# A change to a kernel

A Trainium2 kernel in Tile. Each change is traced through the code before it is run; then its result is given, and at the end why.

## The inputs

From the reference program:

~~~python
D_MODEL = 1024
BATCH = 1
SEQ = 2048
DEPTH = 1
CONV_WIDTH = D_MODEL
CONV_KERNEL = 31
HEAD_DIM = 64
N_Q_HEADS = 16
N_KV_HEADS = 4
GROUP = N_Q_HEADS // N_KV_HEADS
ATTN_WIDTH = N_Q_HEADS * HEAD_DIM
KV_WIDTH = N_KV_HEADS * HEAD_DIM
WINDOW = 128
BLOCK = 128
ROPE_THETA = 10000.0
RMS_EPS = 1e-5
LN_EPS = 1e-5
N_BRANCHES = 2
SECTION_WIDTHS = (
    2 * CONV_WIDTH,
    CONV_WIDTH,
    ATTN_WIDTH,
    KV_WIDTH,
    KV_WIDTH,
    ATTN_WIDTH,
    N_BRANCHES * D_MODEL,
)
SPLIT_POINTS = tuple(int(v) for v in np.cumsum(SECTION_WIDTHS)[:-1])
IN_WIDTH = sum(SECTION_WIDTHS)
kernel_name = "hybrid_conformer_conv_swa_sink_gated_block"
_drawn_inputs = setup_inputs
def setup_inputs(seed: int = 0) -> dict:
    key = jax.random.key(seed)
    ks = jax.random.split(key, 13)
    f32 = jnp.float32
    x = jax.random.normal(ks[0], (BATCH, SEQ, D_MODEL), f32)
    norm_g = 1.0 + 0.02 * jax.random.normal(ks[1], (DEPTH, D_MODEL), f32)
    w_in = jax.random.normal(ks[2], (DEPTH, D_MODEL, IN_WIDTH), f32) * D_MODEL ** -0.5
    conv_dw_w = jax.random.normal(ks[3], (DEPTH, CONV_KERNEL, CONV_WIDTH), f32) * CONV_KERNEL ** -0.5
    conv_dw_b = 0.02 * jax.random.normal(ks[4], (DEPTH, CONV_WIDTH), f32)
    conv_ln_g = 1.0 + 0.02 * jax.random.normal(ks[5], (DEPTH, CONV_WIDTH), f32)
    conv_ln_b = 0.02 * jax.random.normal(ks[6], (DEPTH, CONV_WIDTH), f32)
    w_conv_out = jax.random.normal(ks[7], (DEPTH, CONV_WIDTH, D_MODEL), f32) * CONV_WIDTH ** -0.5
    attn_sinks = 0.5 * jax.random.normal(ks[8], (DEPTH, N_Q_HEADS), f32)
    w_attn_out = jax.random.normal(ks[9], (DEPTH, ATTN_WIDTH, D_MODEL), f32) * ATTN_WIDTH ** -0.5
    w_out = jax.random.normal(ks[10], (DEPTH, D_MODEL, D_MODEL), f32) * D_MODEL ** -0.5
    final_norm_g = 1.0 + 0.02 * jax.random.normal(ks[11], (D_MODEL,), f32)
    return {"x": x, "norm_g": norm_g, "w_in": w_in, "conv_dw_w": conv_dw_w,
            "conv_dw_b": conv_dw_b, "conv_ln_g": conv_ln_g, "conv_ln_b": conv_ln_b,
            "w_conv_out": w_conv_out, "attn_sinks": attn_sinks, "w_attn_out": w_attn_out,
            "w_out": w_out, "final_norm_g": final_norm_g}
def setup_inputs(seed=0):
    import zlib
    import numpy as np
    out = dict(_drawn_inputs(seed))
    spreads = {}
    factors = {'norm_g': 8.0,
     'conv_dw_b': 25.215,
     'conv_ln_g': 108.55,
     'conv_ln_b': 106.38,
     'attn_sinks': 200.0,
     'final_norm_g': 22.616}
    for name, (base, spread) in spreads.items():
        noise = np.random.default_rng([zlib.crc32(name.encode()), seed]).standard_normal(out[name].shape)
        drawn = base * np.exp(spread * noise) if base else spread * noise
        out[name] = __import__('jax').numpy.asarray(drawn.astype(out[name].dtype))
    for name, factor in factors.items():
        out[name] = (out[name] * factor).astype(out[name].dtype)
    return out
~~~

## The kernel

This version passes the check below. Parts that the changes do not touch are left out, as marked.

~~~python
from collections import deque
from contextlib import ExitStack
import numpy as np
import concourse.bass as bass
import concourse.tile as tile
from concourse import mybir
from concourse._compat import with_exitstack
from concourse.masks import make_identity
F32 = mybir.dt.float32
F32R = mybir.dt.float32r
I32 = mybir.dt.int32
AF = mybir.ActivationFunctionType
ALU = mybir.AluOpType
AX = mybir.AxisListType
P = 128
S = 2048
D = 1024
KC = D // P
T = 1024
NSWEEP = S // T
NB = T // P
TH = 512
TAPS = 31
HALO = TAPS - 1
HD = 64
NH = 16
NKV = 4
GQ = NH // NKV
C_GLU_A, C_GLU_B, C_CGATE, C_Q, C_K, C_V, C_AGATE, C_MC, C_MA = (
    0, 1024, 2048, 3072, 4096, 4352, 4608, 5632, 6656)
QKV = GQ * HD + 2 * HD
EPS = 1e-5
# ... lines 33 to 40 stand in the diff
                 w_conv, sinks, w_attn, w_out, fin_g, cos_t, sin_t, out):
    nc = tc.nc
    pe, act, dve, pool = nc.tensor, nc.scalar, nc.vector, nc.gpsimd
    const = ctx.enter_context(tc.tile_pool(name="const", bufs=1))
    slots = ctx.enter_context(tc.tile_pool(name="slots", bufs=1))
    stage = ctx.enter_context(tc.tile_pool(name="stage", bufs=3))
    work = ctx.enter_context(tc.tile_pool(name="work", bufs=2))
    mm_ps = ctx.enter_context(tc.tile_pool(name="mm_ps", bufs=4, space=bass.MemoryType.PSUM))
    tp_ps = ctx.enter_context(tc.tile_pool(name="tp_ps", bufs=2, space=bass.MemoryType.PSUM))
    sc_ps = ctx.enter_context(tc.tile_pool(name="sc_ps", bufs=1, space=bass.MemoryType.PSUM))
    dram = ctx.enter_context(tc.tile_pool(name="dram", bufs=1, space=bass.MemoryType.DRAM))
    x2, out2 = x[0], out[0]
    win = w_in[0].rearrange("(k p) e -> p k e", p=P)
    wconv = w_conv[0].rearrange("(k p) e -> p k e", p=P)
    wattn = w_attn[0].rearrange("(k p) e -> p k e", p=P)
    wout = w_out[0].rearrange("(k p) e -> p k e", p=P)
    def f(ap):
        return ap.bitcast(F32)
    H = [f"h{i}" for i in range(16)]
    A = [f"a{i}" for i in range(16)]
    C = [f"c{i}" for i in range(8)]
    WIDE = set(C) | {"a14", "a15", "h14", "h15"}
    def slot(tag, shape, dt, name):
        n = int(np.prod(shape[1:]))
        full = HALO + T + 2 if tag in WIDE else 1024
        t = slots.tile([P, full], dt, tag=tag, name=name)
        v = t[:, 0:n]
        if len(shape) == 3:
            v = v.rearrange("p (a b) -> p a b", b=shape[2])
        elif len(shape) == 4:
            v = v.rearrange("p (a b c) -> p a b c", b=shape[2], c=shape[3])
        return v
    def t2k(name, dt=F32):
        return work.tile([P, TH], dt, tag="t2k", name=name, bufs=5)
    ident = const.tile([P, P], F32, name="ident")
    make_identity(nc, ident)
    ident_r = const.tile([P, P], F32R, name="ident_r")
    dve.tensor_copy(out=ident_r, in_=ident)
    ones = const.tile([P, P], F32, name="ones")
    dve.memset(ones, 1.0 / D)
    causal = const.tile([P, P], F32, name="causal")
    dve.memset(causal, 1.0)
    pool.affine_select(out=causal, in_=causal, pattern=[[-1, P]], compare_op=ALU.is_ge, fill=0.0,
                       base=0, channel_multiplier=1)
    causal_i = causal.bitcast(I32).unsqueeze(1).broadcast_to([P, GQ, P])
# ... lines 86 to 92 stand in the diff
    for i, r in enumerate((norm_g, conv_b, ln_g, ln_b)):
        nc.sync.dma_start(out=rows[TAPS + i:TAPS + i + 1], in_=r)
    par = const.tile([P, KC, NR], F32, name="par")
    tp = tp_ps.tile([P, 512], F32, tag="tp", name="tp_par")
    for k in range(KC):
        pe.transpose(out=tp[:, k * NR:(k + 1) * NR], in_=rows[0:NR, k * P:(k + 1) * P],
                     identity=ident[0:NR, 0:NR])
    dve.tensor_copy(out=par, in_=tp[:, 0:KC * NR].rearrange("p (k r) -> p k r", r=NR))
    def tap(c, j):
        return par[:, c, j:j + 1]
    g_norm = par[:, :, TAPS:TAPS + 1]
# ... lines 104 to 109 left out
    glu_halo = const.tile([P, KC, HALO], F32, name="glu_halo")
    dve.memset(glu_halo, 0.0)
    spill = {n: dram.tile([NSWEEP * KC, P, T], F32, name=f"d_{n}")
             for n in ("att", "ag", "cg", "ma", "mc")}
    d_kh = dram.tile([NKV, P, 2 * P], F32, name="d_kh")
    d_vh = dram.tile([NKV, P, 2 * HD], F32, name="d_vh")
    class Line:
# ... lines 117 to 126 stand in the diff
                    self.bg_t += self.every
                    continue
                if not self.bg:
                    self.bg_t = max(self.bg_t, self.t)
                due = [c for c in self.late if c[0] <= self.t]
                for c in due:
                    if c[2]():
                        self.late.remove(c)
                        self.step(c[1], c[2])
                        break
                else:
                    return
        def step(self, chain, ok):
            got = next(chain, None)
            if got is not None:
                self.t += got[0]
# ... lines 143 to 149 stand in the diff
            self.finish_bg()
            while self.late:
# ... lines 152 to 165 stand in the diff
    def load_w(src, name):
        parts = []
        for kh in range(2):
            raw = stage.tile([P, 4, P], F32, tag="raw", name=f"raw_{name}{kh}")
            nc.sync.dma_start(out=raw, in_=src[:, 4 * kh:4 * kh + 4, :])
            hi = stage.tile([P, 4, P], F32R, tag="whi", name=f"whi_{name}{kh}")
            lo = stage.tile([P, 4, P], F32R, tag="wlo", name=f"wlo_{name}{kh}")
            act.copy(hi, raw)
            split_lo(lo, raw, hi, pool)
            parts.append((hi, lo))
        return lambda k: (parts[k // 4][0][:, k % 4, :], parts[k // 4][1][:, k % 4, :])
    def project(src, rhs, name, evac):
        got = {}
        def prefetch():
            got["w"] = load_w(src, name)
        def blocks():
            for half in range(2):
                ps = mm_ps.tile([P, TH], F32, tag="mm", name=f"mm_{name}{half}")
                for k in range(KC):
                    whi, wlo = got["w"](k)
                    r = rhs(k, half)
                    for i, (a, b) in enumerate(((whi, r[:, 0, :]), (whi, r[:, 1, :]), (wlo, r[:, 0, :]))):
                        pe.matmul(out=ps, lhsT=a, rhs=b, start=(k == 0 and i == 0),
                                  stop=(k == KC - 1 and i == 2))
                    if k == KC - 1:
                        evac(half, ps)
                    yield 3 * MM_US
        return prefetch, blocks
# ... lines 194 to 196 left out
    def make_tiles(tags, half, name):
        return [slot(tags[half * 8 + k], [P, 2, TH], F32R, f"{name}{half}_{k}") for k in range(KC)]
    def build_h(s, b, tiles):
        r0 = s * T + b * P
        xt, ss = [], work.tile([P, 2], F32, tag="ss", name=f"ss{s}_{b}")
        for i in range(2):
            xh = stage.tile([P, TH], F32, tag="raw", name=f"x{s}_{b}_{i}")
            nc.sync.dma_start(out=xh, in_=x2[r0:r0 + P, i * TH:(i + 1) * TH])
            act.activation(out=t2k(f"sq{s}_{b}_{i}"), in_=xh, func=AF.Square,
                           accum_out=ss[:, i:i + 1])
            xt.append(xh)
        rs = work.tile([P, 2], F32, tag="rs", name=f"rs{s}_{b}")
        dve.tensor_tensor(out=rs[:, 0:1], in0=ss[:, 0:1], in1=ss[:, 1:2], op=ALU.add)
        act.activation(out=rs[:, 1:2], in_=rs[:, 0:1], func=AF.Sqrt, bias=eps, scale=1.0 / D)
        dve.reciprocal(out=rs[:, 0:1], in_=rs[:, 1:2])
        for i in range(2):
            dve.tensor_scalar(out=xt[i], in0=xt[i], scalar1=rs[:, 0:1], scalar2=None, op0=ALU.mult)
        yield 0.0, 8.0
        for i in range(2):
            tp = tp_ps.tile([P, 4, P], F32, tag="tp", name=f"tpx{s}_{b}_{i}")
            for j in range(4):
                pe.transpose(out=tp[:, j, :], in_=xt[i][:, j * P:(j + 1) * P], identity=ident)
            hs = t2k(f"hs{s}_{b}_{i}").rearrange("p (a b) -> p a b", b=P)
            dve.tensor_tensor(out=hs, in0=tp, in1=g_norm[:, 4 * i:4 * i + 4, :].broadcast_to([P, 4, P]),
                              op=ALU.mult)
            c0 = (b % 4) * P
            for j in range(4):
                dst = tiles[4 * i + j]
                act.copy(dst[:, 0, c0:c0 + P], hs[:, j, :])
                split_lo(dst[:, 1, c0:c0 + P], hs[:, j, :], dst[:, 0, c0:c0 + P], dve)
            yield 0.44, (1.0 if i == 0 else 0.0)
# ... lines 228 to 239 stand in the diff
        glu, cv = {}, {}
        csum = work.tile([P, T], F32, tag="ln0", name=f"csum{s}", bufs=1)
        def conv_ops(c):
            ops = []
            def first():
                cv[c] = slot(C[c], [P, T], F32, f"cv{s}_{c}")
                dve.tensor_scalar(out=cv[c], in0=glu[c][:, 0:T], scalar1=tap(c, 0), scalar2=cbias(c),
                                  op0=ALU.mult, op1=ALU.add)
            def nxt(j):
                dve.scalar_tensor_tensor(out=cv[c], in0=glu[c][:, j:j + T], scalar=tap(c, j),
                                         in1=cv[c], op0=ALU.mult, op1=ALU.add)
                if j == TAPS - 1:
                    if c == 0:
                        pool.tensor_copy(out=csum, in_=cv[c])
                    else:
                        pool.tensor_tensor(out=csum, in0=csum, in1=cv[c], op=ALU.add)
            ops.append(first)
            for j in range(1, TAPS):
                ops.append(lambda j=j: nxt(j))
            return ops
        def glu_items(c):
            def ev_b(half, ps):
                if half == 0:
                    glu[c] = slot(glu_slot[c], [P, HALO + T], F32, f"glu{s}_{c}")
                    pool.tensor_copy(out=glu[c][:, 0:HALO], in_=glu_halo[:, c, :])
                o = HALO + half * TH
                act.activation(out=glu[c][:, o:o + TH], in_=ps, func=AF.Sigmoid)
            def ev_a(half, ps):
                g = glu[c][:, HALO + half * TH:HALO + (half + 1) * TH]
                dve.tensor_tensor(out=g, in0=ps, in1=g, op=ALU.mult)
                if half == 1:
                    if s + 1 < NSWEEP:
                        pool.tensor_copy(out=glu_halo[:, c, :], in_=glu[c][:, T:T + HALO])
                    line.bg.extend(conv_ops(c))
            return [project(win[:, :, C_GLU_B + c * P:C_GLU_B + (c + 1) * P], h_rhs, f"gb{s}_{c}", ev_b),
                    project(win[:, :, C_GLU_A + c * P:C_GLU_A + (c + 1) * P], h_rhs, f"ga{s}_{c}", ev_a)]
        def gate_item(kind, col, func, e):
            def ev(half, ps):
                g = t2k(f"{kind}{s}_{e}_{half}")
                act.activation(out=g, in_=ps, func=func)
                nc.sync.dma_start(out=spill[kind][s * KC + e, :, half * TH:(half + 1) * TH], in_=g)
            return project(win[:, :, col + e * P:col + (e + 1) * P], h_rhs, f"{kind}{s}_{e}", ev)
        def load_gate(kind, e, half):
            g = t2k(f"l{kind}{s}_{e}_{half}")
            nc.sync.dma_start(out=g, in_=spill[kind][s * KC + e, :, half * TH:(half + 1) * TH])
# ... lines 285 to 307 stand in the diff
            def prefetch():
                blk = s * NB + b
                cs = work.tile([P, 2, HD], F32, tag="cs", name=f"cs{s}_{g}_{b}", bufs=3)
                nc.sync.dma_start(out=cs[:, 0, :], in_=cos_t[blk * P:(blk + 1) * P, :])
                nc.sync.dma_start(out=cs[:, 1, :], in_=sin_t[blk * P:(blk + 1) * P, :])
                got["cs"] = cs
            def blocks():
                ps = mm_ps.tile([P, TH], F32, tag="mm", name=f"qkv{s}_{g}_{b}")
                c0 = (b % 4) * P
                for k in range(KC):
                    hk = hT[b // 4][k]
                    whi, wlo = wq[g][k]
                    for i, (a, w) in enumerate(((hk[:, 0], whi), (hk[:, 0], wlo), (hk[:, 1], whi))):
                        pe.matmul(out=ps[:, 0:QKV], lhsT=a[:, c0:c0 + P], rhs=w,
                                  start=(k == 0 and i == 0), stop=(k == KC - 1 and i == 2))
                    if k == KC - 1:
                        n = g * NB + b
                        done[n] = 0
                        line.start(attention(g, b, got["cs"], ps),
                                   lambda: n == 0 or done[n - 1] > min(done[n] + 1, 4))
                    yield 3 * MM_US * QKV / TH
            return prefetch, blocks
        def attention(g, b, cs, ps):
            u = f"{s}_{g}_{b}"
            n = g * NB + b
            blk = s * NB + b
            cur = b % 2
            first = blk == 0
            nqk = GQ + 1
            pv = ps[:, 0:nqk * HD].rearrange("p (h d) -> p h d", d=HD)
            ra = t2k(f"ra{u}")[:, 0:nqk * HD].rearrange("p (h d) -> p h d", d=HD)
# ... lines 339 to 348 stand in the diff
            act.copy(v[:, 0, :], vps)
            split_lo(v[:, 1, :], vps, v[:, 0, :], dve)
            pool.tensor_tensor(out=ra, in0=ra, in1=rb, op=ALU.add)
            sq = slot(AT[8 + cur], [P, 1024], F32R, f"sq{u}")
            qhl = sq[:, 0:512].rearrange("p (h a d) -> p h a d", a=2, d=HD)
            khl = sq[:, 512:768].rearrange("p (a r d) -> p a r d", a=2, d=HD)
            kr = ra[:, GQ:GQ + 1, :].broadcast_to([P, 2, HD])
            act.copy(qhl[:, :, 0, :], ra[:, 0:GQ, :])
            act.copy(khl[:, 0], kr)
            split_lo(qhl[:, :, 1, :], ra[:, 0:GQ, :], qhl[:, :, 0, :], dve)
            split_lo(khl[:, 1], kr, khl[:, 0], dve)
            done[n] = 1
            yield 0.0, LAT[0]
            if b == 0:
                kt[g] = work.tile([P, 2, 2, P], F32R, tag="kT", name=f"kT{s}_{g}", bufs=1)
                if s > 0:
                    nc.sync.dma_start(out=f(kt[g][:, :, 1, :]), in_=d_kh[g].rearrange("p (a b) -> p a b", b=P))
            tq = tp_ps.tile([P, GQ, P], F32R, tag="tp", name=f"tq{u}")
            for h in range(GQ):
                pe.transpose(out=tq[:, h, :], in_=sq[:, h * P:(h + 1) * P], identity=ident_r)
            tk = tp_ps.tile([P, GQ, P], F32R, tag="tp", name=f"tk{u}")
# ... lines 370 to 375 left out
            if b == NB - 1 and s + 1 < NSWEEP:
                nc.sync.dma_start(out=d_kh[g].rearrange("p (a b) -> p a b", b=P), in_=f(kT[:, :, cur, :]))
                nc.sync.dma_start(out=d_vh[g].rearrange("p (a b) -> p a b", b=HD), in_=f(v))
            done[n] = 2
            yield 0.34, LAT[1]
            sc = sc_ps.tile([P, GQ, 2, P], F32, tag="sc", name=f"sc{u}")
            for h in range(GQ):
                for j in range(2):
                    if first:
# ... lines 385 to 388 left out
            ss = slot(AT[10 + cur], [P, 1024], F32, f"ss{u}")
            sb = ss[:, 0:512].rearrange("p (h q) -> p h q", q=P)
            oT = ss[:, 512:768].rearrange("p (a q) -> p a q", q=P)
            if first:
                pool.memset(sb, NEG)
            else:
                act.copy(sb, sc[:, :, 1 - cur, :])
# ... lines 396 to 406 stand in the diff
                               bias=ngm[:, h:h + 1], accum_out=den[:, h:h + 1])
            dve.tensor_tensor(out=den, in0=den, in1=es, op=ALU.add)
            dve.reciprocal(out=rinv, in_=den)
            pool.tensor_tensor(out=sb, in0=sb, in1=rinv.unsqueeze(2).broadcast_to([P, GQ, P]), op=ALU.mult)
            done[n] = 3
            yield 0.87, LAT[2]
            if b == 0 and s > 0:
                vt[(g, -1)] = work.tile([P, 2, HD], F32R, tag="vn", name=f"vnh{s}_{g}", bufs=4)
                nc.sync.dma_start(out=f(vt[(g, -1)]), in_=d_vh[g].rearrange("p (a b) -> p a b", b=HD))
            tpp = tp_ps.tile([P, GQ, P], F32, tag="tp", name=f"tpp{u}")
            for h in range(GQ):
                pe.transpose(out=tpp[:, h, :], in_=sb[:, h, :], identity=ident)
            pt = slot(AT[12], [P, 2, GQ, P], F32R, f"pt{u}")
            act.copy(pt[:, 0], tpp)
            split_lo(pt[:, 1], tpp, pt[:, 0], dve)
            if first:
                seq = [(v, pt)]
            else:
                pc = slot(AT[13], [P, 2, GQ, P], F32R, f"pc{u}")
                for i in range(2):
                    pool.affine_select(out=pc[:, i], in_=f(pt[:, i]), pattern=[[0, GQ], [1, P]],
                                       compare_op=ALU.is_ge, fill=0.0, base=0, channel_multiplier=-1)
                    pool.affine_select(out=pt[:, i], in_=f(pt[:, i]), pattern=[[0, GQ], [-1, P]],
                                       compare_op=ALU.is_gt, fill=0.0, base=0, channel_multiplier=1)
                seq = [(v, pc), (vt[(g, b - 1)], pt)]
            done[n] = 4
            yield 0.44, LAT[3]
            ov = tp_ps.tile([P, GQ, P], F32, tag="tp", name=f"ov{u}")
            nm = 2 * len(seq)
# ... lines 436 to 447 stand in the diff
                in_=oT)
            done[n] = 6
            yield nm * MM_US, 0.0
        gates = [gate_item("ag", C_AGATE, AF.Silu, e) for e in range(KC)]
# ... lines 452 to 471 stand in the diff
            for half in range(2):
                pe.matmul(out=st[:, half * TH:(half + 1) * TH], lhsT=ones,
                          rhs=src[:, half * TH:(half + 1) * TH], start=True, stop=True)
            ln[key] = st
        def ln_center(c):
            dve.tensor_tensor(out=cv[c], in0=cv[c], in1=ln["mu"], op=ALU.subtract)
            if c == 0:
                ln["v"] = work.tile([P, T], F32, tag="ln0", name=f"vsum{s}", bufs=1)
            for half in range(2):
                hs = slice(half * TH, (half + 1) * TH)
                if c == 0:
                    act.activation(out=ln["v"][:, hs], in_=cv[c][:, hs], func=AF.Square)
                else:
                    q = t2k(f"sq{s}_{c}_{half}")
                    act.activation(out=q, in_=cv[c][:, hs], func=AF.Square)
                    pool.tensor_tensor(out=ln["v"][:, hs], in0=ln["v"][:, hs], in1=q, op=ALU.add)
        def ln_rstd():
            ln_stats(ln["v"], "var")
            r = work.tile([P, T], F32, tag="ln0", name=f"rstd{s}", bufs=1)
            act.activation(out=r, in_=ln["var"], func=AF.Sqrt, bias=eps)
            dve.reciprocal(out=r, in_=r)
            ln["r"] = r
        def ln_apply(c):
            dve.tensor_tensor(out=cv[c], in0=cv[c], in1=ln["r"], op=ALU.mult)
            act.activation(out=cv[c], in_=cv[c], func=AF.Silu, scale=lng(c), bias=lnb(c))
        def ln_chain():
            yield 0.0, 8.0
            ln_stats(csum, "mu")
            line.bg.extend([lambda c=c: ln_center(c) for c in range(KC)])
            line.bg.append(lambda: line.start(ln_chain2()))
            yield 1.7, 0.0
        def ln_chain2():
            yield 0.0, 8.0
            ln_rstd()
            line.bg.extend([lambda c=c: ln_apply(c) for c in range(KC)])
            yield 1.7, 0.0
        aT, uT = [], []
        def gated(dst, kind, e, half, other):
            g = load_gate(kind, e, half)
            dve.tensor_tensor(out=g, in0=g, in1=other(), op=ALU.mult)
            put_split(dst, g, dve)
        u_ops = [lambda e=e, h=h: gated(uT[h][e], "cg", e, h, lambda: cv[e][:, h * TH:(h + 1) * TH])
# ... lines 514 to 536 stand in the diff
                if not mT:
                    mT.extend(make_tiles(AT, h, f"mT{s}_") for h in range(2))
                g = load_gate("mc", e, half)
                dve.tensor_tensor(out=g, in0=ps, in1=g, op=ALU.mult)
                pool.tensor_tensor(out=g, in0=g, in1=mp[e][:, half * TH:(half + 1) * TH], op=ALU.add)
# ... lines 542 to 560 stand in the diff
            nc.sync.dma_start(out=raw, in_=wout[:, k, n * TH:(n + 1) * TH])
            w = slot(C[k], [P, 2, TH], F32R, f"wo{s}_{n}_{k}")
            act.copy(w[:, 0, :], raw)
            split_lo(w[:, 1, :], raw, w[:, 0, :], dve)
            wo[(n, k)] = w
        def finish_block(n, b, ps):
            r0 = s * T + b * P
            ns = slice(n * TH, (n + 1) * TH)
            dve.tensor_tensor(out=y[b][:, ns], in0=ps, in1=y[b][:, ns], op=ALU.add)
            act.activation(out=t2k(f"ysq{s}_{n}_{b}"), in_=y[b][:, ns], func=AF.Square,
                           accum_out=yss[b][:, n:n + 1])
            if n == 0:
                return
            rs = work.tile([P, 2], F32, tag="rs", name=f"yrs{s}_{b}")
            dve.tensor_tensor(out=rs[:, 0:1], in0=yss[b][:, 0:1], in1=yss[b][:, 1:2], op=ALU.add)
            act.activation(out=rs[:, 1:2], in_=rs[:, 0:1], func=AF.Sqrt, bias=eps, scale=1.0 / D)
            dve.reciprocal(out=rs[:, 0:1], in_=rs[:, 1:2])
            for i in range(2):
                iv = slice(i * TH, (i + 1) * TH)
# ... lines 580 to 594 stand in the diff
                    m, w = mT[b // 4][k], wo[(n, k)]
                    for i, (a, r) in enumerate(((m[:, 0], w[:, 0]), (m[:, 0], w[:, 1]), (m[:, 1], w[:, 0]))):
                        pe.matmul(out=ps, lhsT=a[:, c0:c0 + P], rhs=r, start=(k == 0 and i == 0),
# ... lines 598 to 613 stand in the diff
    inv = (10000.0 ** (-np.arange(0, HD, 2, dtype=np.float32) / np.float32(HD)).astype(np.float64))
    inv = inv.astype(np.float32)
    ang = (np.arange(S, dtype=np.float32)[:, None] * inv[None, :]).astype(np.float32)
    c = np.cos(ang.astype(np.float64)).astype(np.float32)
    n = np.sin(ang.astype(np.float64)).astype(np.float32)
    return np.ascontiguousarray(np.concatenate([c, c], 1)), np.ascontiguousarray(np.concatenate([-n, n], 1))
def kernel(**inputs):
    import concourse.bacc as _bacc
    from concourse.bass_utils import run_bass_kernel_spmd as _run
# ... lines 623 to 626 left out
    for name, a in given:
        arrays[f"in_{name}_dram"] = a
        args.append(nc.dram_tensor(f"in_{name}_dram", a.shape, F32, kind="ExternalInput").ap())
    args.append(nc.dram_tensor("out_0_dram", (1, S, D), F32, kind="ExternalOutput").ap())
# ... lines 631 to 635 left out
~~~

## The check

Each version is built for the chip and then run in the instruction-level simulator with its race detector on. The run must end, and the outputs must be finite and agree with the reference within bounds. A version can fail by a data race, a semaphore race, a deadlock, NaN or inf, wrong values, a read of memory that it has not written, or a refusal by the build. The simulator fills memory that was never written with NaN and refuses most reads of bytes that still belong to an earlier tile. Tile gives a tile its slot at its first write; tiles of one tag take their slots in the order in which the code first writes them, while other ready work may be reordered; a deadlock over slots is found when the kernel is built.

## Change 1, to the kernel above

~~~diff
--- before.py
+++ after.py
@@ -33,8 +33,9 @@
 NEG = -1e30
 MM_US = 0.216
 G_EVERY = 3
+G_FIRST = 3
 CONV_EVERY = 2.2
-LAT = (5.0, 2.5, 7.0, 6.0)
+LAT = (8.0, 5.0, 15.0, 8.0)
 SCALE = HD ** -0.5
 @with_exitstack
 def hybrid_block(ctx: ExitStack, tc: tile.TileContext, x, norm_g, w_in, conv_w, conv_b, ln_g, ln_b,
@@ -86,7 +87,9 @@
     eps = const.tile([P, 1], F32, name="eps")
     dve.memset(eps, EPS)
     sink_bc = const.tile([P, NH], F32, name="sink_bc")
+    nsink = const.tile([P, NH], F32, name="nsink")
     nc.sync.dma_start(out=sink_bc, in_=sinks.partition_broadcast(P).rearrange("p o h -> p (o h)"))
+    dve.tensor_scalar(out=nsink, in0=sink_bc, scalar1=-1.0, scalar2=None, op0=ALU.mult)
     NR = TAPS + 4
     rows = slot(A[0], [P, D], F32, "rows")
     nc.sync.dma_start(out=rows[0:TAPS], in_=conv_w[0])
@@ -117,10 +120,13 @@
         t = 0.0
         late = []
         bg = deque()
+        soon = deque()
         bg_t = 0.0
         every = 2.0
         def spend(self, us):
             self.t += us
+            if self.soon:
+                self.soon.popleft()()
             while True:
                 if self.bg and self.bg_t <= self.t:
                     self.bg.popleft()()
@@ -143,7 +149,7 @@
                 self.late.append((self.t + got[1], chain, ok))
         def start(self, chain, ok=lambda: True):
             self.step(chain, ok)
-        def finish_bg(self, upto=None):
+        def finish_bg(self):
             while self.bg:
                 self.bg.popleft()()
         def finish(self):
@@ -152,14 +158,16 @@
                 self.t = max(self.t, min(c[0] for c in self.late))
                 self.spend(0.1)
         def run(self, items):
-            items = list(items)
-            if items:
-                items[0][0]()
-            for i, (_, blocks) in enumerate(items):
-                if i + 1 < len(items):
-                    items[i + 1][0]()
-                for us in blocks():
-                    self.spend(us)
+            held = None
+            for item in items:
+                item[0]()
+                if held is not None:
+                    for us in held[1]():
+                        self.spend(us)
+                held = item
+            for us in held[1]():
+                self.spend(us)
+            self.finish()
     line = Line()
     def split_lo(out_, full, hi, eng):
         eng.tensor_tensor(out=out_, in0=full, in1=f(hi), op=ALU.subtract)
@@ -228,12 +236,40 @@
     h_tags = [H, H[8:16] + A[0:8]]
     a_tags = [A, H[0:8] + A[8:16]]
     ht = [make_tiles(h_tags[0], h, "hT0_") for h in range(2)]
-    for b in range(NB):
-        for _ in build_h(0, b, ht[b // 4]):
-            pass
-    for s in range(NSWEEP):
+    def build_h_first(half):
+        xs = []
+        ss = work.tile([P, 2, 4], F32, tag="ss0", name=f"ssf{half}")
+        for j in range(4):
+            r0 = (4 * half + j) * P
+            xt = slot(A[8 + 4 * half + j], [P, D], F32, f"xf{half}_{j}")
+            nc.sync.dma_start(out=xt, in_=x2[r0:r0 + P, :])
+            sq = slot(C[j], [P, D], F32, f"sqf{half}_{j}")
+            act.activation(out=sq, in_=xt, func=AF.Square, accum_out=ss[:, 0, j:j + 1])
+            act.activation(out=ss[:, 1, j:j + 1], in_=ss[:, 0, j:j + 1], func=AF.Sqrt, bias=eps,
+                           scale=1.0 / D)
+            dve.reciprocal(out=ss[:, 0, j:j + 1], in_=ss[:, 1, j:j + 1])
+            dve.tensor_scalar(out=xt, in0=xt, scalar1=ss[:, 0, j:j + 1], scalar2=None, op0=ALU.mult)
+            xs.append(xt)
+        yield 0.0, 6.0
+        for k in range(KC):
+            tp = tp_ps.tile([P, 4, P], F32, tag="tp", name=f"tpf{half}_{k}")
+            for j in range(4):
+                pe.transpose(out=tp[:, j, :], in_=xs[j][:, k * P:(k + 1) * P], identity=ident)
+            d = ht[half][k].rearrange("p a (j t) -> p a j t", t=P)
+            act.activation(out=d[:, 0], in_=tp, func=AF.Copy, scale=g_norm[:, k, :])
+            dve.scalar_tensor_tensor(out=d[:, 1], in0=tp, scalar=g_norm[:, k, :], in1=f(d[:, 0]),
+                                     op0=ALU.mult, op1=ALU.subtract)
+            yield 0.44, 0.8
+    def program():
+        for s in range(NSWEEP):
+            yield from sweep(s)
+    def sweep(s):
         AT, HT = a_tags[s], h_tags[s]
-        hT = ht
+        if s == 0:
+            for _ in build_h_first(0):
+                pass
+            line.start(build_h_first(1))
+        hT = list(ht)
         def h_rhs(k, half):
             return hT[half][k]
         glu_slot = [C[7], C[6], C[5], C[4], AT[14], AT[15], C[7], AT[14]]
@@ -285,23 +321,24 @@
             return g
         wq, kt, vt = {}, {}, {}
         def load_qkv(g):
-            tiles = []
-            for kp in range(4):
-                hi = slot(AT[kp], [P, 2, QKV], F32R, f"wqh{s}_{g}_{kp}")
-                lo = slot(AT[4 + kp], [P, 2, QKV], F32R, f"wql{s}_{g}_{kp}")
-                for j in range(2):
-                    k = 2 * kp + j
-                    raw = stage.tile([P, QKV], F32, tag="raw", name=f"rawq{s}_{g}_{k}")
-                    nc.sync.dma_start(out=raw[:, 0:GQ * HD],
-                                      in_=win[:, k, C_Q + g * GQ * HD:C_Q + (g + 1) * GQ * HD])
-                    nc.sync.dma_start(out=raw[:, GQ * HD:GQ * HD + HD],
-                                      in_=win[:, k, C_K + g * HD:C_K + (g + 1) * HD])
-                    nc.sync.dma_start(out=raw[:, GQ * HD + HD:QKV],
-                                      in_=win[:, k, C_V + g * HD:C_V + (g + 1) * HD])
-                    act.copy(hi[:, j, :], raw)
-                    split_lo(lo[:, j, :], raw, hi[:, j, :], pool)
-                    tiles.append((hi[:, j, :], lo[:, j, :]))
-            wq[g] = tiles
+            tiles, wq[g] = {}, []
+            def load(k):
+                kp, j = divmod(k, 2)
+                if j == 0:
+                    tiles["hi"] = slot(AT[2 * kp], [P, 2, QKV], F32R, f"wqh{s}_{g}_{kp}")
+                    tiles["lo"] = slot(AT[2 * kp + 1], [P, 2, QKV], F32R, f"wql{s}_{g}_{kp}")
+                hi, lo = tiles["hi"][:, j, :], tiles["lo"][:, j, :]
+                raw = stage.tile([P, QKV], F32, tag="raw", name=f"rawq{s}_{g}_{k}")
+                nc.sync.dma_start(out=raw[:, 0:GQ * HD],
+                                  in_=win[:, k, C_Q + g * GQ * HD:C_Q + (g + 1) * GQ * HD])
+                nc.sync.dma_start(out=raw[:, GQ * HD:GQ * HD + HD],
+                                  in_=win[:, k, C_K + g * HD:C_K + (g + 1) * HD])
+                nc.sync.dma_start(out=raw[:, GQ * HD + HD:QKV],
+                                  in_=win[:, k, C_V + g * HD:C_V + (g + 1) * HD])
+                act.copy(hi, raw)
+                split_lo(lo, raw, hi, pool)
+                wq[g].append((hi, lo))
+            return [lambda k=k: load(k) for k in range(KC)]
         done = {}
         def unit_item(g, b):
             got = {}
@@ -339,10 +376,10 @@
             rb = t2k(f"rb{u}")[:, 0:nqk * HD].rearrange("p (h d) -> p h d", d=HD)
             hh = HD // 2
             dve.tensor_tensor(out=ra, in0=pv, in1=cs[:, 0:1, :].broadcast_to([P, nqk, HD]), op=ALU.mult)
-            dve.tensor_tensor(out=rb[:, :, 0:hh], in0=pv[:, :, hh:HD],
-                              in1=cs[:, 1:2, 0:hh].broadcast_to([P, nqk, hh]), op=ALU.mult)
-            dve.tensor_tensor(out=rb[:, :, hh:HD], in0=pv[:, :, 0:hh],
-                              in1=cs[:, 1:2, hh:HD].broadcast_to([P, nqk, hh]), op=ALU.mult)
+            pw = pv.rearrange("p h (a d) -> p h a d", d=hh)
+            dve.tensor_tensor(out=rb.rearrange("p h (a d) -> p h a d", d=hh), in0=pw[:, :, ::-1, :],
+                              in1=cs[:, 1:2, :].rearrange("p o (a d) -> p o a d", d=hh).broadcast_to(
+                                  [P, nqk, 2, hh]), op=ALU.mult)
             v = work.tile([P, 2, HD], F32R, tag="vn", name=f"vn{u}", bufs=4)
             vt[(g, b)] = v
             vps = ps[:, nqk * HD:QKV]
@@ -396,11 +433,11 @@
             dve.copy_predicated(out=sb, mask=causal_i, data=sc[:, :, cur, :])
             st = work.tile([P, 6, GQ], F32, tag="st", name=f"st{u}")
             mx, ngm, es, den, rinv, dlt = (st[:, i, :] for i in range(6))
-            sk = sink_bc[:, g * GQ:(g + 1) * GQ]
-            dve.tensor_reduce(out=mx, in_=sb, axis=AX.X, op=ALU.max)
-            dve.scalar_tensor_tensor(out=mx, in0=mx, scalar=SCALE, in1=sk, op0=ALU.mult, op1=ALU.max)
-            dve.tensor_scalar(out=ngm, in0=mx, scalar1=-1.0, scalar2=None, op0=ALU.mult)
-            dve.tensor_tensor(out=dlt, in0=sk, in1=mx, op=ALU.subtract)
+            hd = slice(g * GQ, (g + 1) * GQ)
+            dve.tensor_reduce(out=mx, in_=sb, axis=AX.X, op=ALU.max, negate=True)
+            dve.scalar_tensor_tensor(out=ngm, in0=mx, scalar=SCALE, in1=nsink[:, hd], op0=ALU.mult,
+                                     op1=ALU.min)
+            dve.tensor_tensor(out=dlt, in0=sink_bc[:, hd], in1=ngm, op=ALU.add)
             act.activation(out=es, in_=dlt, func=AF.Exp)
             for h in range(GQ):
                 act.activation(out=sb[:, h, :], in_=sb[:, h, :], func=AF.Exp, scale=SCALE,
@@ -436,12 +473,10 @@
             for i in range(nm):
                 vv, pp = seq[i // 2]
                 pe.matmul(out=ov, lhsT=vv, rhs=pp[:, i % 2], start=(i == 0), stop=(i == nm - 1))
-            for i in range(2):
-                lo_, hi_ = slice(0, HD), slice(HD, P)
-                for par_h, own, other in ((0, lo_, hi_), (1, hi_, lo_)):
-                    act.copy(oT[own, i, :], ov[other, 2 * i + par_h, :])
-                    dve.tensor_tensor(out=oT[own, i, :], in0=ov[own, 2 * i + par_h, :], in1=oT[own, i, :],
-                                      op=ALU.add)
+            ovp = ov.rearrange("p (i r) q -> p i r q", r=2)
+            for r, own, other in ((0, slice(0, HD), slice(HD, P)), (1, slice(HD, P), slice(0, HD))):
+                act.copy(oT[own], ovp[other, :, r, :])
+                dve.tensor_tensor(out=oT[own], in0=ovp[own, :, r, :], in1=oT[own], op=ALU.add)
             nc.sync.dma_start(
                 out=spill["att"][s * KC + 2 * g:s * KC + 2 * g + 2, :, b * P:(b + 1) * P].rearrange(
                     "c p q -> p c q"),
@@ -452,20 +487,24 @@
         gates += [gate_item("cg", C_CGATE, AF.Silu, e) for e in range(KC)]
         gates += [gate_item("ma", C_MA, AF.Sigmoid, e) for e in range(KC)]
         gates += [gate_item("mc", C_MC, AF.Sigmoid, e) for e in range(KC)]
-        items = []
+        line.every = CONV_EVERY
         nglu = 0
-        line.every = CONV_EVERY
         for i in range(NKV * NB):
             g, b = divmod(i, NB)
             if b == 0:
-                items.append((lambda g=g: load_qkv(g), lambda: ()))
-            if i % G_EVERY == 0 and nglu < KC:
-                items += glu_items(nglu)
+                todo = load_qkv(g)
+                if i == 0 and s == 0:
+                    for load in todo:
+                        load()
+                else:
+                    line.soon.extend(todo)
+                    yield gates.pop(0)
+            yield unit_item(g, b)
+            if i >= G_EVERY * nglu + G_FIRST and nglu < KC:
+                yield from glu_items(nglu)
                 nglu += 1
-            else:
-                items.append(gates.pop(0))
-            items.append(unit_item(g, b))
-        line.run(items)
+            elif i > 2:
+                yield gates.pop(0)
         ln = {}
         def ln_stats(src, key):
             st = sc_ps.tile([P, T], F32, tag="sc", name=f"ln{key}{s}")
@@ -514,23 +553,34 @@
                  for h in range(2) for e in range(KC)]
         a_ops = [lambda e=e, h=h: gated(aT[h][e], "ag", e, h, lambda: load_gate("att", e, h))
                  for h in range(2) for e in range(KC)]
-        def start_tail():
-            line.finish()
+        def tail_chain():
             aT.extend(make_tiles(AT, h, f"aT{s}_") for h in range(2))
             line.every = 2.0
+            line.bg.extend(a_ops)
             line.start(ln_chain())
-            line.bg.extend(a_ops)
+            return
+            yield
+        def start_tail():
+            line.late.append((line.t, tail_chain(), lambda: done[NKV * NB - 1] == 6 and not line.bg))
         def start_u():
             uT.extend(make_tiles(HT, h, f"uT{s}_") for h in range(2))
             line.bg.extend(u_ops)
         mp = {}
-        def ya_item(e):
+        def ya_item(e, first):
             def ev(half, ps):
                 if half == 0:
                     mp[e] = slot(C[e], [P, T], F32, f"mp{s}_{e}")
                 g = load_gate("ma", e, half)
                 dve.tensor_tensor(out=mp[e][:, half * TH:(half + 1) * TH], in0=ps, in1=g, op=ALU.mult)
-            return project(wattn[:, :, e * P:(e + 1) * P], lambda k, half: aT[half][k], f"ya{s}_{e}", ev)
+            prefetch, blocks = project(wattn[:, :, e * P:(e + 1) * P], lambda k, half: aT[half][k],
+                                       f"ya{s}_{e}", ev)
+            if not first:
+                return prefetch, blocks
+            def first_blocks():
+                line.finish()
+                start_u()
+                yield from blocks()
+            return prefetch, first_blocks
         mT = []
         def yc_item(e):
             def ev(half, ps):
@@ -542,19 +592,19 @@
                 put_split(mT[half][e], g, dve)
             return project(wconv[:, :, e * P:(e + 1) * P], lambda k, half: uT[half][k], f"yc{s}_{e}", ev)
         start_tail()
-        line.run(gates)
-        line.finish()
-        start_u()
-        line.run([ya_item(e) for e in range(KC)])
-        line.finish()
-        line.run([yc_item(e) for e in range(KC)])
+        yield from gates
+        yield ya_item(0, True)
+        for e in range(1, KC):
+            yield ya_item(e, False)
+        for e in range(KC):
+            yield yc_item(e)
         gb = [stage.tile([P, TH], F32, tag=t, name=f"gb{s}_{i}") for i, t in enumerate(("whi", "wlo"))]
         for i in range(2):
             nc.sync.dma_start(out=gb[i], in_=fin_g[i * TH:(i + 1) * TH].partition_broadcast(P))
         y, yss = {}, {}
         nxt_h = s + 1 < NSWEEP
         if nxt_h:
-            ht = [make_tiles(h_tags[s + 1], 0, f"hT{s + 1}_"), None]
+            ht[:] = [make_tiles(h_tags[s + 1], 0, f"hT{s + 1}_"), None]
         wo = {}
         def load_wo(n, k):
             raw = stage.tile([P, TH], F32, tag="raw", name=f"rawo{s}_{n}_{k}")
@@ -580,15 +630,14 @@
                 dve.scalar_tensor_tensor(out=y[b][:, iv], in0=y[b][:, iv], scalar=rs[:, 0:1],
                                          in1=gb[i], op0=ALU.mult, op1=ALU.mult)
             nc.sync.dma_start(out=out2[r0:r0 + P, :], in_=y[b])
-        for k in range(KC):
-            load_wo(0, k)
-        for n in range(2):
-            for b in range(NB):
-                r0 = s * T + b * P
+        def out_item(n, b):
+            r0 = s * T + b * P
+            def prefetch():
                 if n == 0:
                     y[b] = slot(HT[b], [P, T], F32, f"y{s}_{b}")
                     nc.sync.dma_start(out=y[b], in_=x2[r0:r0 + P, :])
                     yss[b] = work.tile([P, 2], F32, tag="yss", name=f"yss{s}_{b}", bufs=NB)
+            def blocks():
                 ps = mm_ps.tile([P, TH], F32, tag="mm", name=f"o{s}_{n}_{b}")
                 c0 = (b % 4) * P
                 for k in range(KC):
@@ -598,16 +647,22 @@
                                   stop=(k == KC - 1 and i == 2))
                     if n == 0 and b == NB - 1:
                         load_wo(1, k)
-                    line.spend(3 * MM_US)
-                finish_block(n, b, ps)
+                    if k == KC - 1:
+                        finish_block(n, b, ps)
+                    yield 3 * MM_US
                 if nxt_h:
                     if n == 0 and b % 2 == 1:
                         line.start(build_h(s + 1, b // 2, ht[0]))
-                    if n == 1 and b >= 3 and b < 7:
+                    if n == 1 and 3 <= b < 7:
                         if b == 3:
                             ht[1] = make_tiles(h_tags[s + 1], 1, f"hT{s + 1}_")
                         line.start(build_h(s + 1, b + 1, ht[1]))
-        line.finish()
+            return prefetch, blocks
+        line.soon.extend([lambda k=k: load_wo(0, k) for k in range(KC)])
+        for n in range(2):
+            for b in range(NB):
+                yield out_item(n, b)
+    line.run(program())
 _INS = ["x", "norm_g", "w_in", "conv_dw_w", "conv_dw_b", "conv_ln_g", "conv_ln_b", "w_conv_out",
         "attn_sinks", "w_attn_out", "w_out", "final_norm_g"]
 def rope_tables():
~~~

### Trace

1. Hunks in diff order.
- `LAT` grows to `(8.0, 5.0, 15.0, 8.0)`; `G_FIRST = 3`.
- `nsink` [P,16] is written on DVE from `sink_bc`.
- `Line` gains `soon`; `run` takes a generator, keeps one item `held`, and calls `finish` once at the end.
- `build_h_first` replaces the first `build_h` loop: tags A[8..15], C[0..3], new tag `ss0`, two `tp` banks.
- `sweep(s)` becomes a generator; `hT = list(ht)`.
- `load_qkv` returns eight loads; hi/lo tags are re-paired within AT[0..7].
- The RoPE swap uses `pw[:, :, ::-1, :]`; the softmax uses a negated max; the `oT` copies merge.
- Item order changes: units 0 to 3 come with nothing between, and gates only when `i > 2`.
- The tail becomes a chain in `late`, the out loop becomes items (`out_item`), and `ya_item` is now yielded; the final `line.finish()` per sweep disappears.

2. Softmax algebra. `negate=True` gives mx = -max(sb). Then ngm = min(SCALE·mx, -sink) = -max(SCALE·max, sink), and dlt = sink + ngm = sink - m. `nsink` is written by `dve.tensor_scalar` after the sink DMA into `sink_bc`. The values match the old form, also for sinks near 100 in size.

3. RoPE swap. rb[h,0,:] receives pv[h,1,:]·sin[0:32] and rb[h,1,:] receives pv[h,0,:]·sin[32:64], the same products as the two removed instructions. One PSUM input and one SBUF input on VectorE is legal. The Trainium skill says each later dim is a step and count; it notes +1 or -1 steps for a perf mode and does not otherwise rule on a negative outer step.

4. `oT`: head 2i+r sits at `ovp[:, i, r, :]`, so r=0 goes to partitions 0:64 with other = 64:128, and r=1 the reverse. This agrees with the removed loop over i.

5. Is `ht[1]` complete before its first read in sweep 0? The start at t=0 sets the chain due at 6.0; eight steps at about 1.4 to 1.5 us apart end near t=17. The first reader of half 1 is `gb0_0` half 1, after four units (4·8·0.486 = 15.55) plus 5.18, and t also grows by the chain's own 8·0.44. The reads come after t=20. The d layout `p a (j t)` covers [P,2,4,128] of each tile, both hi and lo. `xs` sits in A[8..15], and attention's first use of A[12] (`pt`) comes at stage 3, past t=30. Order holds.

6. Is `ht[1]` of sweep 1 complete, now that no `finish` closes sweep 0? `build_h(1,7, ...)` starts after `out_item(1,6)` at t0, due t0+8. `out_item(1,7)` takes 5.18 and the first gate's half 0 another 5.18. The first transposes fall at about t0+8.4, the second group near t0+10.2, before half 1 begins. `hT = list(ht)` runs before `out_item(1,7)`'s blocks, but `ht[1]` was assigned after `out_item(1,3)`. Narrow, though in order.

7. Early first writes caused by the lookahead: `load_wo(0,7)` is traced after block 7 of `yc7` half 0, while half 1 still reads `mp[7]` in tag C[7]. The new tile waits for a release that depends on that later pool add. The add needs a matmul result, a `t2k` gate load, and weights already loaded into `whi`/`wlo`; none of them waits on the `wo` tile. `raw` is held meanwhile, but half 1 needs no new `raw`. No cycle. The sweep-1 loads into H[6], H[7] against `y[7]` behave the same way: `finish_block(1,7)` needs nothing from those loads.

8. The longer latencies, with the closer units: how many `vn` tiles are alive at once? Tag `vn` has `bufs=4` and serves two writers:
- `v = work.tile([P, 2, HD], F32R, tag="vn", name=f"vn{u}", bufs=4)`, first written in stage 0 by `act.copy(v[:, 0, :], vps)`;
- `vt[(g, -1)] = work.tile(... tag="vn", name=f"vnh{s}_{g}", bufs=4)`, only for `b == 0 and s > 0`, first written in stage 3 by the DMA from `d_vh`.

9. Sweep 0 first, where no `vnh` exists. v4 needs v0, which is released by unit 1's `ov`; unit 1's later stages use kT, qT, tp, sc, ss, st, pt, pc and never a new `vn`. So sweep 0 drains.

10. Sweep 1, g=0, by hand. At i=0 and s=1 the generator yields a gate, then `unit_item(0,0)`. For i=0, 1, 2 neither `i >= G_EVERY * nglu + G_FIRST` (needs 3) nor `i > 2` holds. So units 0, 1, 2, 3 follow one another, and `glu_items(0)` comes after unit 3.

Each unit yields eight times 3·0.216·384/512 = 0.486. Stage 0 runs at k=7 through `line.start`, which calls `self.step(chain, ok)` without consulting `ok`. With unit 0's stage 0 at T0, the stage 0 of units 1, 2, 3 falls at about T0+3.9, T0+7.8, T0+11.7, plus at most about 2 us of added chain time.

Unit 0's own stages: stage 1 not before T0+8; its yield adds 0.34 and 5.0, so stage 2 not before T0+13.34; that adds 0.87 and 15.0, so stage 3 not before T0+29.2. The `vnh1_0` DMA is in stage 3. Hence the code's order of first writes in `vn` is v0, v1, v2, v3, vnh. Under the old item order glu and gate items stood between units and stage 3 came near T0+15.7, so far fewer were ahead.

11. Can any of the four slots be released before `vnh` is written?
- v0 is read by unit 0's `ov` and by unit 1's `ov`, as `vt[(g, b - 1)]`.
- Unit 0 is not `first`, since blk = 8, so `seq = [(v, pc), (vt[(g, b - 1)], pt)]` and its `ov` reads `vt[(0,-1)]`, the halo. It waits for `vnh`.
- Unit 1's `ov` reads its `pt`, in tag AT[12] of the `slots` pool with `bufs=1`. That `pt` cannot be written until unit 0's `pt` is released, after unit 0's `ov`.
- v1 needs unit 2's `ov`, v2 unit 3's, v3 unit 4's; all wait on the same `pt` chain.

So `vnh` waits for a `vn` slot, every `vn` slot waits directly or through `pt` on unit 0's `ov`, and that waits for `vnh`. Reordering other ready work cannot help: first writes in one tag keep code order, and v3 precedes vnh. Leftover sweep-0 `vn` tiles are released and offer no fifth slot.

12. Could the left-out lines change this? They hold, among other lines, the `tk` copies, the scores, and the `par` helpers; the tag, the buffer count, the yields, and the item order are all printed. The `ok` test only delays later stages further. It cannot bring `vnh` forward.

13. Remaining places. `nsink` and `ss0` add little space. `scalar_tensor_tensor` from `tp` has a single PSUM tensor operand. `tail_chain`'s condition `done[NKV * NB - 1] == 6` is met by the last unit. `first_blocks` calls `line.finish()` before `start_u()`. No other fault appears.

14. Forecast: the `vn` cycle at the start of sweep 1 does not depend on the schedule, and it should be found while the kernel is built. The negative-step view is a lesser doubt. The expected first failure is a deadlock over slots.

Verdict before the run: it deadlocks (chance of passing: 6 in 100).

### Result

The version deadlocked.

~~~text
DeadlockException: Deadlock detected!
Tile kT1_1_11256 (needed by I-11257, InstDMACopy from kernel.py::402) is waiting for a slot of tag 'kT' of pool 'work' (bufs=1); all of that tag's slots are held by kT1_0_9876.
Tile glu1_7_14667 (needed by I-14668, InstTensorCopy from kernel.py::300) is waiting for a slot of tag 'a14' of pool 'slots' (bufs=1); all of that tag's slots are held by glu1_4_12604.
Tile vnh1_0_10073 (needed by I-10074, InstDMACopy from kernel.py::452) is waiting for a slot of tag 'vn' of pool 'work' (bufs=4); all of that tag's slots are held by vn1_0_0_9785, vn1_0_1_9826, vn1_0_2_9867, vn1_0_3_9930.
Tile cs1_0_7_10678 (needed by I-10679, InstDMACopy from kernel.py::348) is waiting for a slot of tag 'cs' of pool 'work' (bufs=3); all of that tag's slots are held by cs1_0_4_10040, cs1_0_5_10209, cs1_0_6_10384.
Tile whi_ag1_21_10329 (needed by I-10331, InstTensorCopy from kernel.py::181) is waiting for a slot of tag 'whi' of pool 'stage' (bufs=3); all of that tag's slots are held by whi_ag1_10_10149, whi_ag1_11_10155, whi_ag1_20_10323.
Tile raw_ga1_10_10558 (needed by I-10559, InstDMACopy from kernel.py::178) is waiting for a slot of tag 'raw' of pool 'stage' (bufs=3); all of that tag's slots are held by raw_ag1_21_10327, raw_gb1_10_10496, raw_gb1_11_10502.
If the tiles on a line above must be live at the same time, raise bufs= for their tag or give some of them another tag.
  line 686, in kernel: with tile.TileContext(nc) as tc:
~~~

## Trying a fix

Steps 8 to 11 found this fault. The message confirms them: `vnh1_0_10073` waits for tag `vn` (bufs=4), held by `vn1_0_0_9785`, `vn1_0_1_9826`, `vn1_0_2_9867` and `vn1_0_3_9930`. The halo load belongs in stage 0, before unit 0's `v`.

~~~diff
--- before.py
+++ after.py
@@ -381,4 +381,7 @@
                               in1=cs[:, 1:2, :].rearrange("p o (a d) -> p o a d", d=hh).broadcast_to(
                                   [P, nqk, 2, hh]), op=ALU.mult)
+            if b == 0 and s > 0:
+                vt[(g, -1)] = work.tile([P, 2, HD], F32R, tag="vn", name=f"vnh{s}_{g}", bufs=4)
+                nc.sync.dma_start(out=f(vt[(g, -1)]), in_=d_vh[g].rearrange("p (a b) -> p a b", b=HD))
             v = work.tile([P, 2, HD], F32R, tag="vn", name=f"vn{u}", bufs=4)
             vt[(g, b)] = v
@@ -448,7 +451,4 @@
             done[n] = 3
             yield 0.87, LAT[2]
-            if b == 0 and s > 0:
-                vt[(g, -1)] = work.tile([P, 2, HD], F32R, tag="vn", name=f"vnh{s}_{g}", bufs=4)
-                nc.sync.dma_start(out=f(vt[(g, -1)]), in_=d_vh[g].rearrange("p (a b) -> p a b", b=HD))
             tpp = tp_ps.tile([P, GQ, P], F32, tag="tp", name=f"tpp{u}")
             for h in range(GQ):
~~~

First writes now run vnh, v0, v1, v2, v3 in every group of sweep 1, whatever the latencies. Each `ov` reads two neighbours of that order, so `v3` waits only for unit 0's `ov`, which no longer needs a later `vn` slot. No space is added, and `d_vh` was written in sweep 0. The remaining risk is a fault in the later part of sweep 1, or in the negative-step view, that the deadlock hid. Chance of passing: 85 in 100.

The patched version deadlocked.

~~~text
DeadlockException: Deadlock detected!
Tile mp1_0_16777 (needed by I-16780, InstTensorTensor from kernel.py::574) is waiting for a slot of tag 'c0' of pool 'slots' (bufs=1); all of that tag's slots are held by cv1_0_10145.
Tile mp1_1_16859 (needed by I-16862, InstTensorTensor from kernel.py::574) is waiting for a slot of tag 'c1' of pool 'slots' (bufs=1); all of that tag's slots are held by cv1_1_10873.
Tile mm_ya1_20_16918 (needed by I-16919, InstMatmult from kernel.py::196) is waiting for a slot of tag 'mm' of pool 'mm_ps' (bufs=4); all of that tag's slots are held by mm_ya1_00_16746, mm_ya1_01_16781, mm_ya1_10_16827, mm_ya1_11_16863.
Tile y1_0_17918 (needed by I-17919, InstDMACopy from kernel.py::638) is waiting for a slot of tag 'h8' of pool 'slots' (bufs=1); all of that tag's slots are held by uT1_0_0_16730.
[cut]
~~~

### A second try, on top of the first

The first fault is gone; another that it hid shows. `mp1_0_16777` waits for `c0`, held by `cv1_0_10145`; the message is cut. `finish` empties `bg` before its `late` loop, not inside it, where `spend` takes only what is due, so most of the eight `ln_apply` that `ln_chain2` adds can survive it. The numbers from `mm_ya1_00_16746` to `mm_ya1_20_16918` fit seven leftovers ahead of `u_ops`. `cv[0]` is last read by the ninth u op, now behind five ya evacuations; each takes a `t2k` (bufs=5) gate tile that waits on `mp`, so that op gets none. The change set it off by starting the tail inside the gates and calling `finish` in `first_blocks`. A repair must empty both queues before `start_u`; doing it in `finish` covers every caller, including a late `ln_center` or chain start.

~~~diff
--- before.py
+++ after.py
@@ -158,4 +158,5 @@
                 self.t = max(self.t, min(c[0] for c in self.late))
                 self.spend(0.1)
+                self.finish_bg()
         def run(self, items):
             held = None
~~~

After each late step `bg` is drained, and an op that starts a chain keeps the loop going, so `finish` ends with both queues empty. Then u ops start at once; the ninth falls near 16 to 18 us, behind about three ya evacuations at 5.18 us each, which leaves `t2k` slots free. Program order of center, apply and u ops is kept, and no space is added. The end of sweep 1 and the simulated values remain untested. Chance of passing: 82 in 100.

The patched version passed the check.

The run confirms both patches together; the second patch was not run without the first, and nothing was run on a chip. The printed part of the second message has no `t2k` line, so the full `t2k` tag is inferred from the code and the order of the tiles. It cures the fault for the check and gives up placing leftover `ln_apply` among ya blocks; the halo also holds its `vn` slot longer. `u_ops` still takes all of half 0 first, so `t2k` room rests on pacing. The fifth gate tile waits first for its matmul, `mm_ya1_20`, whose `mm` slot the four stuck evacuations hold. "A repair must empty both queues before `start_u`" is too strict: any order or slot count that leaves the ninth u op a `t2k` tile would do. "calling `finish` in `first_blocks`" is no new drain, as the old code had `line.finish()` before `start_u()`. The seven leftovers rest on a guess at left-out `put_split`.

## Why change 1 failed

For the first fault, the rule is that first writes in one tag keep code order, as stated under "The check". Before the change, a gate of 16·0.648 = 10.37 or glu items of twice that stood before each unit, and stage 3 was due at 15.71. Only v0 and v1 then preceded the halo.

For the second, the same rule holds within `t2k`, in a cycle that runs across several tags. A tile that takes a `t2k` slot and then waits for an `mp` slot must not be able to fill `t2k` ahead of the operation that frees the matching `cv`. That operation needs a `t2k` tile too. `gated(uT[1][0], ...)` is the ninth of `u_ops`, so whatever stands before it in `bg` counts, at 2.0 each against 5.18 per ya evacuation.

The old code had the same `finish`, but it called `line.finish()` before the LN chain and then ran all the remaining gates, which probably gave `bg` time to empty before `start_u()`. The change starts the tail only when the last unit is done and `bg` is empty, with longer `LAT`.

On a chip. The build stops while the instructions are being ordered, so no program exists and nothing reaches a chip.

The trace in hindsight. The forecast was right about the first failure. Steps 10 and 11 decided it, and they hold. Recounted, 29.21, 15.71 and 15.55 hold too.

Step 13 is false in "No other fault appears". It took `line.finish()` before `start_u()` as enough, without asking what `finish` leaves in `bg` when its `late` loop adds operations. The second run showed the deadlock that follows.

Step 1 is false in "gates only when `i > 2`": with `b == 0` the code also yields `gates.pop(0)`, except at i = 0 of sweep 0. Step 10 uses the right order ("the generator yields a gate"), so nothing rested on it.

Step 3's doubt about `::-1` is settled for the build and simulator only: the patched version keeps that line. Step 3 also passes over the SBUF page of the Trainium skill, which reports VectorE reads of SBUF with a later step of one row backwards, measured on trn2. Those are not reads of PSUM.

To carry over. When a change lengthens a chain's delays or packs its units closer, count for each shared tag how many tiles are first written before a late-stage tile of the same tag. If that count reaches `bufs`, check whether any holder can be released without that late tile. Check too that a drain over two queues that feed each other ends with both empty, where the code after it relies on that.
